# A change to a kernel

A Trainium2 kernel in raw Bass. Each change is traced through the code before it is run; then its result is given, and at the end why.

## The inputs

From the reference program:

~~~python
D_MODEL = 1024
BATCH = 1
SEQ = 512
DEPTH = 2
N_A_LAYERS = DEPTH // 2
N_B_LAYERS = DEPTH - N_A_LAYERS
EXPAND = 2
D_A = EXPAND * D_MODEL
POOL_WINDOWS = (2, 4, 8, 16)
N_POOL_GROUPS = len(POOL_WINDOWS)
POOL_GW = D_A // N_POOL_GROUPS
ATTN_PAIRS = ((128, 1), (512, 4), (2048, 16))
N_GROUPS = len(ATTN_PAIRS)
N_HEADS = 16
HEAD_DIM = D_MODEL // N_HEADS
D_B = N_HEADS * HEAD_DIM
BLK = 128
DN_ALPHA = (2 * DEPTH) ** 0.25
DN_BETA = (8 * DEPTH) ** -0.25
LN_EPS = 1e-5
NEG_INF = -1e30
DEPTH_2 = 1
MIX_W = 1024
CONV_K = 3
CONV_GROUPS = 8
HEAD_DIM_2 = 64
N_KV = 4
HPG = N_HEADS // N_KV
KV_W = N_KV * HEAD_DIM_2
L_CMP = 32
STRIDE_CMP = 16
CMP_HIDDEN = 128
L_SEL = 64
N_SEL_BLOCKS = 16
WINDOW = 512
Q_BLOCK = 16
CHUNK = 128
GM_GROUPS = 8
GM_GW = MIX_W // GM_GROUPS
N_BRANCH = 3
EPS = 1e-6
NEG = -1e30
A_OFF = 0
A_COLS = 4 * MIX_W
B_OFF = A_OFF + A_COLS
B_COLS = 2 * MIX_W + 6 * KV_W + 3 * N_HEADS
C_OFF = B_OFF + B_COLS
C_COLS = 3 * MIX_W
G_OFF = C_OFF + C_COLS
def setup_inputs(seed=0):
    out = dict(first_inputs(seed))
    for name, value in second_inputs(seed + 1).items():
        if name != "x":
            out[name + "_2"] = value
    for name, value in third_inputs(seed + 2).items():
        if name != "x":
            out[name + "_3"] = value
    return out
def setup_inputs(seed=0):
    import zlib
    import numpy as np
    out = dict(_drawn_inputs(seed))
    spreads = {}
    factors = {'norm2_w_3': 3.184}
    for name, (base, spread) in spreads.items():
        noise = np.random.default_rng([zlib.crc32(name.encode()), seed]).standard_normal(out[name].shape)
        drawn = base * np.exp(spread * noise) if base else spread * noise
        out[name] = __import__('jax').numpy.asarray(drawn.astype(out[name].dtype))
    for name, factor in factors.items():
        out[name] = (out[name] * factor).astype(out[name].dtype)
    return out
~~~

## The kernel

This version passes the check below. Parts that the changes do not touch are left out, as marked.

~~~python
import math
import numpy as np
import concourse.bass as bass
from concourse import mybir
from contextlib import ExitStack
F32 = mybir.dt.float32
F32R = mybir.dt.float32r
ACT = mybir.ActivationFunctionType
ALU = mybir.AluOpType
AX = mybir.AxisListType
P = 128
S = 512
D = 1024
KT = D // P
DEPTH = 2
ALPHA = (2 * DEPTH) ** 0.25
LN_EPS = 1e-5
EPS = 1e-6
NH, HD, NG = 16, 64, 3
RING = 8
# ... lines 21 to 26 left out
CTX = 256
CH = 128
LEVELS = 7
EARLY = 6
MOD_FIRST = 8
EARLY_G2 = 6
KEPT = 16
KEPT_FIRST = 20
# ... lines 35 to 46 left out
    at, out = 0, {}
# ... lines 48 to 55 left out
def hybrid_jobs():
    pre = [(n, i) for n in ("kc", "vc", "ks", "kw") for i in range(2)] + [("v", q) for q in range(4)]
# ... lines 58 to 60 left out
    slots = []
# ... lines 62 to 90 left out
def build(nc, d, out_t):
# ... lines 92 to 94 left out
    with ctx:
# ... lines 96 to 109 left out
        def sem(name):
            phase_sems.append(nc.alloc_semaphore(name=name))
            return phase_sems[-1]
# ... lines 113 to 128 left out
        psum = ctx.enter_context(nc.psum_tensor("psum", [P, 8, S], F32))
# ... lines 130 to 136 left out
        def tiles(t0, n):
            return arena[:, t0 * S:(t0 + n) * S].rearrange("p (k n) -> p k n", n=S)
# ... lines 139 to 143 left out
        mean_d = ccol("mean_d", 0, P)
        mean_h = ccol("mean_h", 0, P)
        w_in = [lasting(f"w_in{s}") for s in range(RING)]
        w_used = lasting("w_used")
# ... lines 148 to 152 left out
        bk_free = [lasting(f"bk_free{b}") for b in range(8)]
# ... lines 154 to 159 left out
        def bank_take(pe, b):
            if bk_uses[b]:
                pe.wait_ge(bk_free[b], bk_uses[b])
            bk_uses[b] += 1
        def stay_busy(pe, b, n):
            bank_take(pe, b)
            for i in range(n):
                last = nc.tensor.matmul(psum[:, b], mean_d, con[:, 0:S], start=True, stop=True)
            last.then_inc(bk_free[b], 1)
# ... lines 169 to 189 left out
        def keep_high(act, t, j, hi, hi_in, kept):
            act.wait_ge(w_in[t % RING], 16 * (t // RING + 1))
            if j >= len(hi):
                act.wait_ge(kept, 32 * (j - len(hi) + 1))
# ... lines 194 to 200 left out
        def keep_store(sp, t, j, hi, lo_in, kept, to):
            sp.wait_ge(lo_in, j + 1)
            sp.dma_start(half_store[to, 0], hi[j % len(hi)].bitcast(F32)).then_inc(kept, 16)
            sp.dma_start(half_store[to, 1], lo_part(t).bitcast(F32)).then_inc(kept, 16)
        def halve_tiles(pool, t0, n, by_act=()):
            highs = 0
            for t in range(t0, t0 + n):
                i = split_no[t]
                src = ring[:, t % RING * 1024:(t % RING + 1) * 1024]
# ... lines 210 to 212 left out
                else:
# ... lines 214 to 216 left out
                    if t == 0:
# ... lines 218 to 222 left out
                        nc.gpsimd.tensor_scalar(hi_part(t)[:, 256:], src[:, 256:], 1.0, 1.0, ALU.mult, ALU.mult)
                        pool.drain()
                        nc.gpsimd.tensor_tensor(lo_part(t)[:, 256:], src[:, 256:], hi_part(t)[:, 256:].bitcast(F32),
                                                ALU.subtract)
                        pool.drain().then_inc(w_split, 1)
                        continue
                    nc.gpsimd.tensor_scalar(hi_part(t), src, 1.0, 1.0, ALU.mult, ALU.mult)
                    pool.drain()
                nc.gpsimd.tensor_tensor(lo_part(t), src, hi_part(t).bitcast(F32), ALU.subtract)
                pool.drain().then_inc(w_split, 1)
        def parts_of(t, width=P):
            return (w.rearrange("p (b m) -> p b m", m=width) for w in (hi_part(t), lo_part(t)))
        def three(out, w_hi, w_lo, a_hi, a_lo, start, stop):
# ... lines 236 to 242 stand in the diff
                bank_take(pe, bank)
            for k in range(KT):
                if lo_sem is not None:
                    pe.wait_ge(lo_sem, k0 + k + 1)
                if kept is not None and k == KT - 1:
# ... lines 248 to 253 stand in the diff
            for t, bank in jobs:
                pe.wait_ge(w_split, split_no[t] + 1)
                bank_take(pe, bank)
                parts.append((bank, *parts_of(t)))
            for k in range(KT):
                pe.wait_ge(lo_sem, k + 1)
                for i, (bank, w_hi, w_lo) in enumerate(parts):
                    last = three(psum[:, bank], w_hi[:, k], w_lo[:, k], hi[k], lo[k], k == 0, k == KT - 1)
# ... lines 262 to 265 left out
        m2_row_in, m2_turned, c_in = lasting("m2_row_in"), lasting("m2_turned"), lasting("c_in")
        mod2 = small[:, 16:40].rearrange("p (m i) -> p m i", i=1)
        mod3 = small[:, 88:184].rearrange("p (m i) -> p m i", i=2)
        c2, c3 = (vecs[:, 256 * i:256 * (i + 1)].rearrange("p (k i) -> p k i", i=32) for i in range(2))
        b_ada = par[:, PCOL["b_ada"]:PCOL["b_ada"] + 24]
        def strip_product(vec, k, bank, w):
# ... lines 272 to 297 stand in the diff
                            pe.wait_ge(a_sem, KT)
                        w_hi, w_lo = parts_of(w0)
                        bank_take(pe, m % 4)
# ... lines 301 to 361 stand in the diff
                low(KT - 1)
# ... lines 363 to 391 stand in the diff
                t = t0 + q
                pe.wait_ge(w_in[t % RING], 16 * (t // RING + 1))
                for kk in range(2):
                    k = 2 * q + kk
                    last = strip_product(vec, k, bank, wide(t % RING)[:, kk])
                last.then_inc(w_used, 1)
        def mod_row(act, t0, row, bank, row_in):
            act.wait_ge(w_used, t0 + 4)
            nc.scalar.activation(row, psum[:, bank], ACT.Copy).then_inc(bk_free[bank], 1)
            act.drain().then_inc(row_in, 1)
        def mod_turn(pe, g, row, n_vec, bank, row_in, turned):
            pe.wait_ge(row_in, g + 1)
            bank_take(pe, bank)
            for m in range(4):
                last = nc.tensor.matmul(psum[:, bank, n_vec * m:n_vec * (m + 1)], row[:, m * P:(m + 1) * P],
                                        ccol("strips", 0, n_vec), start=True, stop=True)
            last.then_inc(turned, 1)
# ... lines 409 to 418 left out
        def mod_out(dve, g, dst, n_vec, bias, bank, turned):
# ... lines 420 to 425 left out
            last.then_inc(bk_free[bank], 1)
        def first_block(block):
# ... lines 428 to 449 left out
            O0 = Q0 + 56 + 4 * MOD_FIRST + KEPT_FIRST
# ... lines 451 to 524 left out
            def _(dve):
# ... lines 526 to 531 left out
                for k in range(KT):
                    dve.wait_ge(x_hi_in, k + 1)
                    nc.vector.tensor_tensor(x_lo[k], x_in[:, k], x_hi[k].bitcast(F32),
                                            ALU.subtract).then_inc(x_lo_in, 1)
                def low(o):
                    dve.wait_ge(p_hi_in, o + 1)
                    nc.vector.tensor_tensor(p_lo[o], pl[:, o], p_hi[o].bitcast(F32),
                                            ALU.subtract).then_inc(p_lo_in, 1)
                dve.wait_ge(con_got, 16)
                for o in range(16):
                    dve.wait_ge(u_in, o + 1)
                    g = o // 4
                    src = ubuf[o % 2]
                    u = src
                    for level in range(g + 1):
# ... lines 547 to 549 left out
                        src = dst
# ... lines 551 to 553 left out
                    nc.vector.scalar_tensor_tensor(pl[:, o], src[:, PADS:], 1.0 / WINDOWS[g],
                                                   u[:, PADS:], ALU.mult,
                                                   ALU.subtract).then_inc(u_free, 1)
# ... lines 557 to 591 left out
            def _(dve):
                def low(o):
                    dve.wait_ge(g_hi_in, o + 1)
                    nc.vector.tensor_tensor(g_lo[o], sg[:, o], g_hi[o].bitcast(F32),
                                            ALU.subtract).then_inc(g_lo_in, 1)
# ... lines 597 to 609 left out
            h_hi, h_lo = singles(32, 8), singles(40, 8)
            h_sem = residual_norm(block, W0, 2, g_hi, g_lo, g_lo_in, x_in, tiles(24, KT), h, h_hi, h_lo,
# ... lines 612 to 624 left out
            def _(pe):
                for i in range(6):
                    g = i % 3
                    for q in range(4):
# ... lines 629 to 631 left out
                        for kk in range(2):
# ... lines 633 to 635 left out
                            for j in range(4):
# ... lines 637 to 640 left out
                                a_hi, a_lo = h_hi[k][:, cols_], h_lo[k][:, cols_]
# ... lines 642 to 654 left out
            def _(act):
                for i in range(6):
                    act.wait_ge(w_used, V0 + 4 * i + 4)
                    if i == 0:
                        act.wait_ge(m2_turned, 2)
# ... lines 660 to 669 left out
            o_hi, o_lo = singles(11, KT), singles(63, KT)
            z_b = tiles(24, KT)
# ... lines 672 to 694 left out
            o_hi_in, o_lo_in = sem("a_o_hi_in"), sem("a_o_lo_in")
# ... lines 696 to 705 left out
            def evacuate(act, p, i):
# ... lines 707 to 710 left out
                else:
                    out, src = qk_tile(p % 2, i), psum[:, b]
                    if i != 3:
                        out, src = out.rearrange("p (r n) -> p r n", r=4), src.rearrange("p (n r) -> p r n", r=4)
                    nc.scalar.activation(out, src, ACT.Copy,
                                         scale=HD ** -0.5 if i < 3 else 1.0).then_inc(bk_free[b], 1)
# ... lines 717 to 737 left out
            def _(pe):
                def qk(n):
# ... lines 740 to 744 left out
                    rows, others = slice(off, off + HD), slice(HD - off, P - off)
# ... lines 746 to 750 left out
                    for c, to in enumerate(strips):
                        k0 = P * max(0, c - 1)
# ... lines 753 to 759 left out
                def output_begin(m):
                    pe.wait_ge(w_split, split_no[O0 + m] + 1)
                    w_hi, w_lo = parts_of(O0 + m)
                    bank_take(pe, 1)
                    for k in range(KT - 1):
                        if m == 0:
                            pe.wait_ge(o_lo_in, k + 1)
# ... lines 767 to 775 left out
                for n in range(NU):
# ... lines 777 to 789 left out
                    if filler(n) is not None:
                        f = 7 * p + n % UN
                        kept = (kept_in, 32 * (keeps.index(f) + 1)) if f in keeps else None
# ... lines 793 to 819 left out
            def _(dve):
# ... lines 821 to 849 left out
                def low(p):
                    dve.wait_ge(o_hi_in, p + 1)
                    nc.vector.tensor_tensor(o_lo[p], gated[:, p], o_hi[p].bitcast(F32),
                                            ALU.subtract).then_inc(o_lo_in, 1)
                def begun(m):
                    dve.wait_ge(w_used, O0 + m + 1)
                    nc.vector.scalar_tensor_tensor(z_b[:, m], h[:, m], ALPHA, psum[:, 1], ALU.mult,
                                                   ALU.add).then_inc(bk_free[1], 1)
# ... lines 858 to 873 left out
                for b in (0, 2, 3, 4, 5, 6, 7):
                    dve.sem_inc(bk_free[b], 1)
                low(PAIRS - 1)
            @block.scalar
            def _(act):
# ... lines 879 to 883 left out
                def high(p):
                    act.wait_ge(gate_done, p + 1)
                    nc.scalar.activation(o_hi[p], gated[:, p], ACT.Copy).then_inc(o_hi_in, 1)
# ... lines 887 to 890 left out
                for n in range(NU):
# ... lines 892 to 917 left out
                    if n in mod_steps:
# ... lines 919 to 922 left out
                            act.wait_ge(pv_done, 16)
                        mod_row(act, mod_at(g), mod_row_at(g), 1, m3_row_in)
                    if n in high_at:
                        high(high_at[n])
# ... lines 927 to 942 stand in the diff
            keep_before = {post[n]: j for j, n in enumerate(keep_at)}
            with_kept = []
            for job in post:
                if job in keep_before:
# ... lines 947 to 956 stand in the diff
                t += 4 if job[0] == "mod" else 1
            END = t
            P0 = at[post[0]]
            x = tiles(0, KT)
            h = tiles(16, KT)
            h_hi, h_lo = singles(8, KT), singles(16, KT)
# ... lines 963 to 965 left out
            rows2 = [tiles(60 + i, 1)[:, 0] for i in range(2)]
# ... lines 967 to 971 left out
            sq, st = tiles(62, 2), tiles(64, 2)
# ... lines 973 to 997 left out
            rooted_s, scaled_k = sem("h_root"), sem("h_scaled")
            h_hi_in, h_lo_in = sem("h_hi_in"), sem("h_lo_in")
# ... lines 1000 to 1003 left out
            ws = arena[:, 36 * S:38 * S].rearrange("p (g i) -> p g i", i=P)
            bank_of = {job: i % 4 for i, job in enumerate(pre[:8])}
            @block.sync
            def _(sp):
                sp.dma_start(tiles(46, 1)[:, 0, 0:KT * 48], d["w_gl"]).then_inc(gl_w_in, 16)
                for i in range(2):
                    sp.dma_start(stack[i][:, 4], d["pos"][:, i * HS:(i + 1) * HS]).then_inc(pos_in, 16)
                load_tiles(sp, T0 + RING, P0 - T0)
# ... lines 1012 to 1018 stand in the diff
                pool.dma_start(rel, d["rel"]).then_inc(rel_in, 16)
                pool.dma_start(cdist, d["cmp_dist"]).then_inc(rel_in, 16)
                for job in (pre + slots)[2:] + post[0:NHI]:
                    if job[0] != "mod":
                        halve_tiles(pool, at[job], 1)
            @block.tensor
            def _(pe):
                bank_take(pe, 4)
                for k in range(KT):
# ... lines 1028 to 1042 stand in the diff
                    w_hi, w_lo = parts_of(w, S)
                    for kk in range(2):
                        k = 2 * q + kk
                        for j in range(4):
# ... lines 1047 to 1049 left out
                            nc.tensor.matmul(psum[:, 4 + j], h_hi[k][:, cols_], w_hi[:, kk], start=(k == 0), stop=False)
                            nc.tensor.matmul(psum[:, 4 + j], h_lo[k][:, cols_], w_hi[:, kk], start=False, stop=False)
                            last = nc.tensor.matmul(psum[:, 4 + j], h_hi[k][:, cols_], w_lo[:, kk], start=False,
# ... lines 1053 to 1078 left out
                for k in range(KT):
                    cols_ = slice(48 * k, 48 * (k + 1))
                    last = three(psum[0:48, 3], wgl_hi[:, cols_], wgl_lo[:, cols_], h_hi[k], h_lo[k],
                                 k == 0, k == KT - 1)
                last.then_inc(gl_done, 1)
            @block.scalar
            def _(act):
                act.wait_ge(summed_k, KT)
# ... lines 1087 to 1102 stand in the diff
                        act.drain().then_inc(pt_in, 1)
                        continue
                    both, g = stack[i // 2], i % 2 * 2
                    by_step = psum[:, b].rearrange("p (j r t) -> p t r j", r=8, t=2)
                    for rows, to, t in ((slice(0, HD), spare[0:HD, i, 0:HS], 1), (slice(HD, P), spare[HD:P, i, 0:HS], 0),
                                        (slice(0, HD), both[0:HD, g], 0), (slice(HD, P), both[HD:P, g + 1], 1)):
                        last = nc.scalar.activation(to.rearrange("p (r j) -> p r j", r=8), by_step[rows, t], ACT.Copy)
                        if t == 0 and rows.start:
# ... lines 1111 to 1123 left out
                for i in range(2):
                    nc.scalar.activation(hid[i], psum[:, i, 0:4 * N_CMP], ACT.Silu,
                                         bias=hb[:, i:i + 1]).then_inc(bk_free[i], 1)
                act.drain().then_inc(hid_in, 1)
                act.wait_ge(w_used, at["q", 0] + 1)
                nc.scalar.activation(qt[:, 0], psum[:, 7], ACT.Copy, scale=HD ** -0.5).then_inc(bk_free[7], 1)
# ... lines 1130 to 1141 left out
            def _(dve):
                for g in (2, 3):
                    mod_out(dve, g, mod2_g, 1, b_ada, 4 + g, m2_turned)
                dve.drain()
                nc.vector.scalar_tensor_tensor(a_col, mod2[:, 8:16], 1.0,
                                               par[:, PCOL["g_pre"]:PCOL["g_pre"] + 8], ALU.add, ALU.mult)
                dve.drain().then_inc(mod_ok, 1)
                dve.wait_ge(rooted_s, 1)
                def low(k):
                    dve.wait_ge(h_hi_in, k + 1)
# ... lines 1152 to 1157 stand in the diff
                        low(k - 2)
                low(KT - 2)
                low(KT - 1)
                dve.sem_inc(bk_free[4], 1)
                for g in (4, 5):
                    mod_out(dve, g, mod2_g, 1, b_ada, 1 + g, m2_turned)
# ... lines 1164 to 1166 left out
                nc.vector.tensor_tensor(wgl_lo, wgl, wgl_hi.bitcast(F32), ALU.subtract).then_inc(wgl_lo_in, 1)
# ... lines 1168 to 1200 left out
            def _(pe):
                def qk(n):
                    p, off, i, g, head = unit(n)
                    w, rows, others = P * (i + 1), slice(off, off + HD), slice(HD - off, P - off)
# ... lines 1205 to 1274 left out
            def _(act):
                def exp(n):
# ... lines 1277 to 1279 left out
                    for c, (lo, hi) in enumerate(((0, N_CMP), (32, 32 + w), (32 + w, 32 + 2 * w))):
                        nc.scalar.activation(score[b][:, lo:hi], score[b][:, lo:hi], ACT.Exp,
                                             bias=nmax[b][:, c:c + 1], accum_out=rsum[b][:, c:c + 1])
                    act.drain().then_inc(exp_done, 1)
                def evacuate(job):
# ... lines 1285 to 1298 left out
                    elif kind == "q":
                        nc.scalar.activation(qt[:, m % 2], psum[:, 7], ACT.Copy, scale=HD ** -0.5).then_inc(bk_free[7], 1)
# ... lines 1301 to 1330 left out
                for n in range(NU):
# ... lines 1332 to 1349 left out
                    if n == NU - 1:
                        for b in (3, 4, 5):
                            act.sem_inc(bk_free[b], 1)
# ... lines 1353 to 1355 left out
            def _(dve):
                dve.wait_ge(rel_in, 32)
                def front(n):
# ... lines 1359 to 1368 left out
                    nc.vector.scalar_tensor_tensor(score[b][:, 0:N_CMP], cdist[:, N_CMP * i:N_CMP * (i + 1)],
                                                   slope, psum[:, 2, 0:N_CMP], ALU.mult,
                                                   ALU.add).then_inc(qk_free, 1)
# ... lines 1372 to 1466 left out
            gv_in, var_in, root_in, gv_ready = sem("p_gv_in"), sem("p_var_in"), sem("p_root_in"), sem("p_gv_ready")
# ... lines 1468 to 1490 left out
            def _(pe):
                def kept(job):
# ... lines 1493 to 2480 left out
        def recurrent_tail(block, mod, a2, head_done, out_done, b_in, y_hi_in, sig_b0, outputs, mean_square, squares,
# ... lines 2482 to 2488 left out
            TAPS = 31
# ... lines 2490 to 2495 left out
            PE_TAPS = 9
# ... lines 2497 to 2589 left out
            def _(act):
# ... lines 2591 to 2630 left out
                for k in range(KT):
# ... lines 2632 to 2634 left out
                    nc.scalar.activation(y_hi[k], cv[:, k], ACT.Silu, scale=pcol("cv_ln_w", k),
                                         bias=pcol("cv_ln_b", k))
                    nc.scalar.activation(cv[:, k], cv[:, k], ACT.Silu, scale=pcol("cv_ln_w", k),
                                         bias=pcol("cv_ln_b", k))
# ... lines 2639 to 2726 left out
            GW, GH = 64, 8
# ... lines 2728 to 2731 left out
            h_hi, h_lo = singles(16, KT), singles(8, KT)
# ... lines 2733 to 2746 left out
            def _(dve):
# ... lines 2748 to 2775 left out
                def low2(k):
                    dve.wait_ge(h_hi_in, k + 1)
                    nc.vector.scalar_tensor_tensor(h_lo[k], h2[:, k], mod[:, 24 + k, 0:1], h_hi[k].bitcast(F32),
                                                   ALU.add, ALU.subtract).then_inc(h_lo_in, 1)
# ... lines 2780 to 2784 left out
                dve.sem_inc(bk_free[7], 1)
# ... lines 2786 to 2788 left out
            def _(act):
# ... lines 2790 to 2795 left out
                for m in range(KT):
                    act.wait_ge(x_done, m + 1)
                    if m >= 3:
                        act.wait_ge(sq_added, m - 2)
                    nc.scalar.activation(sq2[:, m % 2] if m else st2[:, 1], x[:, m], ACT.Square).then_inc(sq_done, 1)
# ... lines 2801 to 2805 left out
                nc.scalar.activation(psum[:, 7], st2[:, 0], ACT.Exp, scale=-0.5).then_inc(root2, 1)
                for k in range(KT):
                    act.wait_ge(scaled2, k + 1)
                    nc.scalar.activation(h_hi[k], h2[:, k], ACT.Identity, bias=mod[:, 24 + k, 0:1]).then_inc(h_hi_in, 1)
            acc2 = [psum[:, 6], psum[:, 7]]
            pre = tiles(72, 2)
# ... lines 2812 to 2827 left out
            def _(act):
                act.wait_ge(grids_zero, 1)
                def gelu(f):
                    act.wait_ge(f_conv, f + 1)
                    nc.scalar.activation(ge[:, f % 2], pre[:, f % 2], ACT.Gelu,
                                         bias=pcol("ffn_b", f)).then_inc(f_gelu, 1)
# ... lines 2834 to 2857 left out
            def _(dve):
                def conv(f):
                    dve.wait_ge(u_in, f + 1)
                    for t in range(9):
                        src = grid[f % 3][:, t // 3:t // 3 + GH, t % 3:t % 3 + GW]
# ... lines 2863 to 2880 left out
                def low(f):
                    dve.wait_ge(gt_hi_in, f + 1)
                    nc.vector.tensor_tensor(t_lo[f], gt[:, f], t_hi[f].bitcast(F32),
                                            ALU.subtract).then_inc(gt_lo_in, 1)
# ... lines 2885 to 2890 left out
                dve.sem_inc(bk_free[6], 1)
                dve.sem_inc(bk_free[7], 1)
# ... lines 2893 to 2897 left out
            def _(pe):
# ... lines 2899 to 2916 left out
                nc.tensor.matmul(psum[:, 7], mean_d, sq3[:, (KT - 1) % 2], start=False, stop=True).then_inc(o_sum, 1)
            @block.vector
            def _(dve):
                for m in range(KT):
# ... lines 2921 to 2925 left out
                    nc.vector.scalar_tensor_tensor(x[:, m], psum[:, m % 4], mod[:, 40 + m, 0:1], x[:, m],
                                                   ALU.mult, ALU.add).then_inc(bk_free[m % 4], 1)
# ... lines 2928 to 2934 left out
            def _(act):
                for m in range(FT):
                    high_of(act, D0 + m)
                for m in range(KT):
# ... lines 2939 to 2941 left out
                    nc.scalar.activation(sq3[:, m % 2] if m else st3[:, 1], x[:, m], ACT.Square).then_inc(o_sq, 1)
# ... lines 2943 to 2948 left out
                nc.scalar.activation(st3[:, 1], st3[:, 0], ACT.Exp, scale=-0.5).then_inc(o_root, 1)
# ... lines 2950 to 2967 left out
        def recurrent_block(block, n_lo_in, kept_in):
            hn = tiles(8, KT)
            mod = small[:, 88:184].rearrange("p (m i) -> p m i", i=2)
# ... lines 2971 to 2973 left out
        block = next_block()
        norm_sems = first_block(block)
        block, n_lo_in, kept_in = hybrid_block(block, *norm_sems)
# ... lines 2977 to 2995 left out
def host(inp):
    a = {k: np.asarray(v) for k, v in inp.items()}
    pair = np.stack([blocks(a["w_in_a"][0][:, :2048]), blocks(a["w_in_a"][0][:, 2048:])], axis=1)
    ws = [pair.reshape(-1, P, 1024)]
    g = a["w_grp_a"][0].reshape(4, 4, P, 4, P).transpose(0, 3, 1, 2, 4).reshape(8, 8, P, P)
    ws += [g.transpose(0, 2, 1, 3).reshape(8, P, 1024), blocks(a["w_out_a"][0])]
    mod = wide_blocks(a["w_mod_3"][0])
    wb, wk = a["w_in_b"][0], a["w_kv"]
    ws += [wide_blocks(wk[:, 3072 + 1024 * i + at:3072 + 1024 * i + at + 512]) for at in (0, 512) for i in range(3)]
    kept = blocks(np.concatenate([a["w_in_3"][0][:, i * D + m * P:i * D + (m + 1) * P] for m in range(KT)
# ... lines 3006 to 3009 left out
        at = P * pr
# ... lines 3011 to 3020 left out
    ada = wide_blocks(a["w_ada_2"][0])
    out_b = blocks(a["w_out_b"][0])
    ws = ws[:3] + [ada[0:8]] + ws[3:] + [out_b[:EARLY], a["w_out_b"][0][None, 7 * P:], out_b[EARLY:], ada[8:16]]
# ... lines 3024 to 3029 left out
    kept = np.concatenate([a["w_in_3"][0][:, i * D + m * P:i * D + (m + 1) * P] for m in range(KT) for i in (0, 4)],
# ... lines 3031 to 3034 left out
    kind = {"kc": blocks(w[:, kv:kv + 256]), "vc": blocks(w[:, kv + 256:kv + 512]),
# ... lines 3036 to 3041 left out
            "br1": blocks(a["w_br_2"][0, 1][perm]), "br2": blocks(a["w_br_2"][0, 2]),
            "gv": wide_blocks(w[:, c0 + D:c0 + 2 * D]), "u": blocks(w[:, c0:c0 + D]), "keep": blocks(kept),
            "gz": blocks(w[:, c0 + 2 * D:c0 + 3 * D]), "o": blocks(a["w_out_2"][0])}
    pre, slots, post = hybrid_jobs()
# ... lines 3046 to 3053 stand in the diff
        "w_gl": gl.reshape(KT, P, 48).transpose(1, 0, 2).reshape(P, -1),
        "w_ck1": a["w_ck1_2"][0], "w_cv1": a["w_cv1_2"][0],
        "w_c2": np.concatenate([a["w_ck2_2"][0], a["w_cv2_2"][0]], axis=1),
# ... lines 3057 to 3068 left out
    part = [w[:, i * D:(i + 1) * D] for i in range(9)]
# ... lines 3070 to 3072 left out
    kind = {"g": blocks(part[7]), "y": blocks(a["w_hg_out_3"][0]), "a": blocks(part[5]), "b": blocks(part[6]),
            "c": blocks(part[8])}
# ... lines 3075 to 3139 left out
~~~

## The check

Each version is built for the chip and then run in the instruction-level simulator with its race detector on. The run must end, and the outputs must be finite and agree with the reference within bounds. A version can fail by a data race, a semaphore race, a deadlock, NaN or inf, wrong values, a read of memory that it has not written, or a refusal by the build. The simulator fills memory that was never written with NaN and refuses most reads of bytes that still belong to an earlier tile.

## Change 1, to the kernel above

~~~diff
--- before.py
+++ after.py
@@ -236,7 +236,7 @@
             nc.tensor.matmul(out, w_hi, a_hi, start=start, stop=False)
             nc.tensor.matmul(out, w_hi, a_lo, start=False, stop=False)
             return nc.tensor.matmul(out, w_lo, a_hi, start=False, stop=stop)
-        def tile_columns(pe, t, bank, hi, lo, k0=0, n_k=KT, lo_sem=None, kept=None):
+        def tile_columns(pe, t, bank, hi, lo, k0=0, n_k=KT, lo_sem=None, kept=None, midway=None):
             pe.wait_ge(w_split, split_no[t] + 1)
             w_hi, w_lo = parts_of(t)
             if k0 == 0:
@@ -248,6 +248,8 @@
                     pe.wait_ge(*kept)
                 last = three(psum[:, bank], w_hi[:, k], w_lo[:, k], hi[k0 + k], lo[k0 + k],
                              k0 + k == 0, k0 + k == n_k - 1)
+                if midway is not None and k == 3:
+                    midway()
             last.then_inc(w_used, 1 if kept is None else 2)
         def tiles_together(pe, jobs, hi, lo, lo_sem):
             parts = []
@@ -272,26 +274,42 @@
             s = slice(32 * (k % 4), 32 * (k % 4) + 32)
             return nc.tensor.matmul(psum[s, bank], vec[:, k], w, start=(k < 4), stop=(k >= 4), skip_group_check=True)
         def residual_norm(block, w0, per_out, a_hi, a_lo, a_sem, resid, z, h, h_hi, h_lo, sq0, scale_of,
-                          bias_of, name, rows, begun=0, then=None):
-            sq, st = tiles(sq0, 2), tiles(sq0 + 2, 2)
+                          bias_of, name, rows, begun=0, square_next=None):
+            st = tiles(sq0 + 2, 2)
+            sq = [tiles(t, 1)[:, 0] for t in (50, 51, 52, 53, sq0, sq0 + 1)]
+            sq_sum, shift_sq = (tiles(t, 1)[:, 0] for t in (54, 55))
+            HELD = 4
             n_w = 1 + KT - begun if begun else KT * per_out
             t_mod = w0 + n_w
-            rest_done, z_added = sem(name + "rest_done"), sem(name + "z_added")
+            second_bank = 4 if square_next is None else 2
+            rest_done, held_in, late_in = sem(name + "rest_done"), sem(name + "held"), sem(name + "late")
+            sq_added, sq_total = sem(name + "sq_added"), sem(name + "sq_total")
+            centre_in, shift_in, shift_sq_in = sem(name + "centre"), sem(name + "shift"), sem(name + "shift_sq")
+            power_in, var_in = sem(name + "power"), sem(name + "var")
+            centred, squared = sem(name + "centred"), sem(name + "squared")
+            rooted_s, scaled_k = sem(name + "rooted"), sem(name + "scaled")
+            h_hi_in, h_lo_in, h_in = sem(name + "h_hi"), sem(name + "h_lo"), sem(name + "h")
+            last_shifts = []
             def tiles_used(m):
                 return w0 + (1 + max(0, m + 1 - begun) if begun else (m + 1) * per_out)
-            z_done, centred, squared = sem(name + "z_done"), sem(name + "centred"), sem(name + "squared")
-            mean_done, summed_k = sem(name + "mean_done"), sem(name + "summed")
-            rooted_s, scaled_k = sem(name + "rooted"), sem(name + "scaled")
-            h_hi_in, h_lo_in = sem(name + "h_hi"), sem(name + "h_lo")
             @block.sync
             def _(sp):
                 load_tiles(sp, w0 + RING, n_w + 8)
             @block.gpsimd
             def _(pool):
                 halve_tiles(pool, w0, n_w)
+                for k in range(1, KT - 1):
+                    pool.wait_ge(squared, k + 1)
+                    nc.gpsimd.tensor_tensor(sq_sum, sq[0] if k == 1 else sq_sum, sq[k % 6], ALU.add)
+                    pool.drain().then_inc(sq_added if k < KT - 2 else sq_total, 1)
             @block.tensor
             def _(pe):
+                def held_mean():
+                    bank_take(pe, 4)
+                    pe.wait_ge(held_in, 1)
+                    nc.tensor.matmul(psum[:, 4], mean_d, st[:, 1], start=True, stop=True).then_inc(centre_in, 1)
                 for m in range(KT):
+                    midway = held_mean if m == KT - 2 else None
                     if m < begun:
                         if m == 0:
                             pe.wait_ge(w_split, split_no[w0] + 1)
@@ -301,61 +319,94 @@
                         three(psum[:, m % 4], w_hi[:, m], w_lo[:, m], a_hi[KT - 1], a_lo[KT - 1], True,
                               True).then_inc(rest_done if m < begun - 1 else w_used, 1)
                     elif begun:
-                        tile_columns(pe, w0 + 1 + m - begun, m % 4, a_hi, a_lo)
+                        tile_columns(pe, w0 + 1 + m - begun, m % 4, a_hi, a_lo, midway=midway)
                     else:
                         for part in range(per_out):
                             tile_columns(pe, w0 + m * per_out + part, m % 4, a_hi, a_lo, part * KT,
-                                         per_out * KT, a_sem if m == 0 else None)
-                bank_take(pe, 4)
-                pe.wait_ge(z_added, 1)
-                nc.tensor.matmul(psum[:, 4], mean_d, st[:, 1], start=True, stop=False)
-                pe.wait_ge(z_done, KT)
-                nc.tensor.matmul(psum[:, 4], mean_d, z[:, KT - 1], start=False, stop=True).then_inc(mean_done, 1)
+                                         per_out * KT, a_sem if m == 0 else None,
+                                         midway=midway if part == 0 else None)
+                bank_take(pe, 7)
+                pe.wait_ge(late_in, 1)
+                nc.tensor.matmul(psum[:, 7], mean_d, st[:, 1], start=True, stop=False)
+                pe.wait_ge(centred, KT)
+                nc.tensor.matmul(psum[:, 7], mean_d, z[:, KT - 1], start=False, stop=True).then_inc(shift_in, 1)
+                bank_take(pe, 5)
+                pe.wait_ge(sq_total, 1)
+                nc.tensor.matmul(psum[:, 5], mean_d, sq_sum, start=True, stop=False)
+                pe.wait_ge(squared, KT)
+                nc.tensor.matmul(psum[:, 5], mean_d, sq[(KT - 1) % 6], start=False, stop=True).then_inc(power_in, 1)
                 pe.wait_ge(c_in, 1)
                 mod_group(pe, t_mod, c2, 6)
-                bank_take(pe, 5)
-                for k in range(KT):
-                    pe.wait_ge(squared, k + 1)
-                    nc.tensor.matmul(psum[:, 5], mean_d, sq[:, k % 2], start=(k == 0),
-                                     stop=(k == KT - 1)).then_inc(summed_k, 1)
-                mod_group(pe, t_mod + 4, c2, 7)
-                if then is not None:
-                    mod_group(pe, t_mod + 8, c2, 0)
-                else:
-                    stay_busy(pe, 0, 4)
+                mod_group(pe, t_mod + 4, c2, second_bank)
+                if square_next is None:
+                    stay_busy(pe, 0, 1)
             @block.vector
             def _(dve):
-                for m in range(KT):
+                def finish(m):
+                    if begun and m < begun - 1:
+                        dve.wait_ge(rest_done, m + 1)
+                    else:
+                        dve.wait_ge(w_used, tiles_used(m))
                     if m < begun:
-                        if m < begun - 1:
-                            dve.wait_ge(rest_done, m + 1)
-                        else:
-                            dve.wait_ge(w_used, tiles_used(m))
                         nc.vector.tensor_tensor(z[:, m], z[:, m], psum[:, m % 4], ALU.add).then_inc(bk_free[m % 4], 1)
                     else:
-                        dve.wait_ge(w_used, tiles_used(m))
                         nc.vector.scalar_tensor_tensor(z[:, m], resid[:, m], ALPHA, psum[:, m % 4],
                                                        ALU.mult, ALU.add).then_inc(bk_free[m % 4], 1)
-                    dve.drain().then_inc(z_done, 1)
-                    if 1 <= m < KT - 1:
-                        nc.vector.tensor_tensor(st[:, 1], st[:, 1] if m > 1 else z[:, 0], z[:, m], ALU.add)
-                        dve.drain()
-                    if m == KT - 2:
-                        dve.sem_inc(z_added, 1)
-                dve.wait_ge(mean_done, 1)
-                for k in range(KT):
-                    nc.vector.tensor_tensor(z[:, k], z[:, k], psum[:, 4], ALU.subtract).then_inc(centred, 1)
-                dve.drain().then_inc(bk_free[4], 1)
-                dve.wait_ge(rooted_s, 1)
+                def centre(k):
+                    nc.vector.scalar_tensor_tensor(z[:, k], psum[:, 4], -KT / HELD, z[:, k], ALU.mult,
+                                                   ALU.add).then_inc(centred, 1)
+                def unshift(k):
+                    nc.vector.tensor_tensor(z[:, k], z[:, k], psum[:, 7], ALU.subtract)
+                def scale(k):
+                    nc.vector.scalar_tensor_tensor(z[:, k], z[:, k], scale_of(k), psum[:, 5], ALU.mult,
+                                                   ALU.mult).then_inc(scaled_k, 1)
                 def low(k):
                     if h_lo is None:
                         return
                     dve.wait_ge(h_hi_in, k + 1)
                     nc.vector.tensor_tensor(h_lo[k], h[:, k], h_hi[k].bitcast(F32),
                                             ALU.subtract).then_inc(h_lo_in, 1)
+                finish(0)
+                for m in range(1, HELD):
+                    finish(m)
+                    dve.drain()
+                    nc.vector.tensor_tensor(st[:, 1], st[:, 1] if m > 1 else z[:, 0], z[:, m], ALU.add)
+                dve.drain().then_inc(held_in, 1)
+                for m in range(HELD, KT - 2):
+                    finish(m)
+                dve.drain()
+                dve.wait_ge(centre_in, 1)
+                for k in range(KT - 2):
+                    centre(k)
+                finish(KT - 2)
+                dve.drain()
+                centre(KT - 2)
+                nc.vector.tensor_tensor(st[:, 1], z[:, HELD], z[:, HELD + 1], ALU.add)
+                nc.vector.scalar_tensor_tensor(z[:, KT - 1], psum[:, 4], -KT / (HELD * ALPHA), resid[:, KT - 1],
+                                               ALU.mult, ALU.add).then_inc(bk_free[4], 1)
+                dve.drain()
+                nc.vector.tensor_tensor(st[:, 1], st[:, 1], z[:, KT - 2], ALU.add).then_inc(late_in, 1)
+                dve.wait_ge(w_used, tiles_used(KT - 1))
+                nc.vector.scalar_tensor_tensor(z[:, KT - 1], z[:, KT - 1], ALPHA, psum[:, (KT - 1) % 4],
+                                               ALU.mult, ALU.add).then_inc(centred, 1)
+                dve.drain().then_inc(bk_free[(KT - 1) % 4], 1)
+                dve.wait_ge(shift_in, 1)
+                dve.wait_ge(squared, KT)
+                unshift(0)
+                unshift(1)
+                dve.wait_ge(power_in, 1)
+                dve.wait_ge(shift_sq_in, 1)
+                nc.vector.tensor_tensor(psum[:, 5], psum[:, 5], shift_sq, ALU.subtract).then_inc(var_in, 1)
+                unshift(2)
+                unshift(3)
+                dve.drain()
+                dve.wait_ge(rooted_s, 1)
                 for k in range(KT):
-                    nc.vector.scalar_tensor_tensor(z[:, k], z[:, k], scale_of(k), psum[:, 5], ALU.mult,
-                                                   ALU.mult).then_inc(scaled_k, 1)
+                    if k == KT // 2:
+                        dve.drain().then_inc(bk_free[7], 1)
+                    scale(k)
+                    if k + 4 < KT:
+                        unshift(k + 4)
                     if k >= 2:
                         low(k - 2)
                 low(KT - 2)
@@ -363,29 +414,38 @@
                 dve.sem_inc(bk_free[5], 1)
             @block.scalar
             def _(act):
+                def shifted(k):
+                    nc.scalar.activation(h[:, k], z[:, k], ACT.Identity, bias=bias_of(k)).then_inc(h_in, 1)
                 nc.scalar.preload_act_table_set(LN_EXP)
                 for k in range(KT):
                     act.wait_ge(centred, k + 1)
-                    if k >= 2:
-                        act.wait_ge(summed_k, k - 1)
-                    nc.scalar.activation(sq[:, k % 2], z[:, k], ACT.Square).then_inc(squared, 1)
-                act.wait_ge(summed_k, KT)
+                    if k >= 6:
+                        act.wait_ge(sq_added, k - 5)
+                    nc.scalar.activation(sq[k % 6], z[:, k], ACT.Square).then_inc(squared, 1)
+                act.wait_ge(shift_in, 1)
+                nc.scalar.activation(shift_sq, psum[:, 7], ACT.Square).then_inc(shift_sq_in, 1)
+                act.wait_ge(var_in, 1)
                 nc.scalar.activation(st[:, 0], psum[:, 5], ACT.Ln, bias=ccol("eps_ln"))
                 act.drain()
                 nc.scalar.activation(psum[:, 5], st[:, 0], ACT.Exp, scale=-0.5).then_inc(rooted_s, 1)
                 mod_row(act, t_mod, rows[0], 6, m2_row_in)
-                for k in range(KT):
-                    act.wait_ge(scaled_k, k + 1)
-                    if h_hi is not None:
+                if square_next is None:
+                    for k in range(KT):
+                        act.wait_ge(scaled_k, k + 1)
                         nc.scalar.activation(h_hi[k], z[:, k], ACT.Identity, bias=bias_of(k))
-                    nc.scalar.activation(h[:, k], z[:, k], ACT.Identity, bias=bias_of(k))
-                    act.drain().then_inc(h_hi_in, 1)
-                    if then is not None:
-                        then(act, k)
-                mod_row(act, t_mod + 4, rows[1], 7, m2_row_in)
-                if then is not None:
-                    mod_row(act, t_mod + 8, rows[2], 0, m2_row_in)
-            return h_lo_in
+                        nc.scalar.activation(h[:, k], z[:, k], ACT.Identity, bias=bias_of(k))
+                        act.drain().then_inc(h_hi_in, 1)
+                    mod_row(act, t_mod + 4, rows[1], second_bank, m2_row_in)
+                else:
+                    for k in range(KT):
+                        act.wait_ge(scaled_k, k + 1)
+                        square_next(act, k, z[:, k], bias_of(k))
+                        if k == 1:
+                            mod_row(act, t_mod + 4, rows[1], second_bank, m2_row_in)
+                        if k >= 2 and k < KT - 1:
+                            shifted(k - 2)
+                    last_shifts.append((h_in, shifted))
+            return h_lo_in if square_next is None else last_shifts[0]
         def mod_group(pe, t0, vec, bank):
             bank_take(pe, bank)
             for q in range(4):
@@ -927,16 +987,16 @@
                 high(PAIRS - 1)
             pre_squared, pre_summed = sem("h_sq"), sem("h_sum")
             pre_sq = tiles(62, 2)
-            def pre_square(act, k):
+            def pre_square(act, k, src, bias):
                 if k >= 2:
                     act.wait_ge(pre_summed, k - 1)
-                nc.scalar.activation(pre_sq[:, k % 2], h[:, k], ACT.Square).then_inc(pre_squared, 1)
-            residual_norm(block, O0 + EARLY, 1, o_hi, o_lo, o_lo_in, h, z_b, h, None, None, 56,
+                nc.scalar.activation(pre_sq[:, k % 2], src, ACT.Square, bias=bias).then_inc(pre_squared, 1)
+            x_in_place, shifted = residual_norm(block, O0 + EARLY, 1, o_hi, o_lo, o_lo_in, h, z_b, h, None, None, 56,
                           lambda k: pcol("ln_g", 8 + k), lambda k: pcol("ln_b", 8 + k), "l2_",
-                          [tiles(i, 1)[:, 0] for i in (48, 49, 60)], EARLY, pre_square)
+                          [tiles(i, 1)[:, 0] for i in (48, 49)], EARLY, pre_square)
             w_at[0] = O0 + 17
-            return pre_squared, pre_summed
-        def hybrid_block(block, squared, summed_k):
+            return pre_squared, pre_summed, x_in_place, shifted
+        def hybrid_block(block, squared, summed_k, x_in_place, shifted):
             T0 = w_at[0]
             pre, slots, post = hybrid_jobs()
             keep_at = [5 + 27 * j // 8 for j in range(KEPT)]
@@ -947,10 +1007,13 @@
                     with_kept.append(("keep", keep_before[job]))
                 with_kept.append(job)
             jobs = pre + slots + with_kept
-            at, t = {}, T0 + 8
+            at, t = {}, T0 + 4
+            LAST_G = T0 + 6
             for job in jobs:
                 if job is None:
                     continue
+                if t == LAST_G:
+                    t += 4
                 at[job] = t
                 if job[0] not in ("mod", "keep"):
                     to_split(t, 1)
@@ -1012,7 +1075,7 @@
             @block.gpsimd
             def _(pool):
                 halve_tiles(pool, at[pre[0]], 2)
-                pool.wait_ge(squared, KT)
+                pool.wait_ge(x_in_place, KT)
                 for i, name in enumerate(("w_ck1", "w_cv1")):
                     pool.dma_start(w1[i], d[name].rearrange("(l d) m -> d l m", d=P)).then_inc(w1_in, 16)
                 pool.dma_start(w2, d["w_c2"]).then_inc(w2_in, 16)
@@ -1028,15 +1091,18 @@
                     pe.wait_ge(squared, k + 1)
                     nc.tensor.matmul(psum[:, 4], mean_d, sq[:, k % 2], start=(k == 0),
                                      stop=(k == KT - 1)).then_inc(summed_k, 1)
-                for g in (2, 3):
-                    mod_turn(pe, g, tiles(46 + g, 1)[:, 0], 1, 4 + g, m2_row_in, m2_turned)
-                mod_group(pe, T0 + 4, c2, 5)
-                stay_busy(pe, 3, 3)
+                    if k == 3:
+                        for g in (2, 3):
+                            mod_turn(pe, g, tiles(46 + g, 1)[:, 0], 1, 4 + g, m2_row_in, m2_turned)
+                mod_group(pe, T0, c2, 0)
+                stay_busy(pe, 3, 2)
                 tiles_together(pe, [(at[job], bank_of[job]) for job in pre[:2]], h_hi, h_lo, h_lo_in)
-                for g in (4, 5):
-                    mod_turn(pe, g, rows2[g - 4], 1, 1 + g, m2_row_in, m2_turned)
-                for job in pre[2:8]:
+                mod_group(pe, LAST_G, c2, 5)
+                for i, job in enumerate(pre[2:8]):
                     tile_columns(pe, at[job], bank_of[job], h_hi, h_lo)
+                    if i == 0:
+                        for g in (4, 5):
+                            mod_turn(pe, g, rows2[g - 4], 1, 1 + g, m2_row_in, m2_turned)
                 for q in range(4):
                     w = at["v", q]
                     pe.wait_ge(w_split, split_no[w] + 1)
@@ -1087,16 +1153,19 @@
                 nc.scalar.activation(st[:, 0], psum[:, 4], ACT.Ln, bias=ccol("eps"))
                 act.drain()
                 nc.scalar.activation(psum[:, 4], st[:, 0], ACT.Exp, scale=-0.5).then_inc(rooted_s, 1)
+                mod_row(act, T0, rows2[0], 0, m2_row_in)
                 act.wait_ge(mod_ok, 1)
                 for k in range(KT):
                     act.wait_ge(scaled_k, k + 1)
                     nc.scalar.activation(h_hi[k], h[:, k], ACT.Identity, bias=mod2[:, k:k + 1]).then_inc(h_hi_in, 1)
-                mod_row(act, T0 + 4, rows2[1], 5, m2_row_in)
+                    if k < 3:
+                        shifted(5 + k)
+                mod_row(act, LAST_G, rows2[1], 5, m2_row_in)
                 act.wait_ge(gl_w_in, 16)
                 nc.scalar.activation(wgl_hi, wgl, ACT.Copy).then_inc(wgl_hi_in, 1)
                 for i, job in enumerate(pre[:8]):
                     b = bank_of[job]
-                    act.wait_ge(w_used, max(at[job], T0 + 1) + 1)
+                    act.wait_ge(w_used, at[job] + 1)
                     if i >= 4:
                         nc.scalar.activation((ks if i < 6 else kw)[:, i % 2], psum[:, b],
                                              ACT.Copy).then_inc(bk_free[b], 1)
@@ -1152,6 +1221,8 @@
                     nc.vector.scalar_tensor_tensor(h_lo[k], h[:, k], mod2[:, k:k + 1], h_hi[k].bitcast(F32),
                                                    ALU.add, ALU.subtract).then_inc(h_lo_in, 1)
                 for k in range(KT):
+                    if k >= 5:
+                        dve.wait_ge(x_in_place, k + 1)
                     nc.vector.scalar_tensor_tensor(h[:, k], x[:, k], a_col[:, k:k + 1], psum[:, 4], ALU.mult,
                                                    ALU.mult).then_inc(scaled_k, 1)
                     if k >= 2:
@@ -3046,8 +3117,8 @@
     with_kept = list(post)
     for j in reversed(range(KEPT)):
         with_kept.insert(5 + 27 * j // 8, ("keep", j))
-    ws = [ada[16:24]] + [mod[4 * m:4 * m + 4] if c == "mod" else kind[c][m:m + 1]
-                         for c, m in pre + slots + with_kept]
+    ws = [mod[4 * m:4 * m + 4] if c == "mod" else kind[c][m:m + 1] for c, m in pre + slots + with_kept]
+    ws = [ada[16:20]] + ws[:2] + [ada[20:24]] + ws[2:]
     gl = w[:, kv + 1536 + D:c0]
     second = ws
     extra = {
~~~

### Trace

1. Hunks in order.
- `tile_columns`: new `midway` hook, called after the k == 3 matmuls.
- `residual_norm` head: `sq` becomes six tiles (50–53, sq0, sq0+1), `sq_sum` is tile 54, `shift_sq` is tile 55, new semaphores, `second_bank` 4 or 2.
- Pool: running adds into `sq_sum`; `squared`, `sq_added`, `sq_total`.
- PE: `held_mean` in bank 4, shift mean in bank 7, power in bank 5, `mod_group` into banks 6 and `second_bank`.
- DVE: `finish`, `centre`, `unshift`, `scale`; banks 4, 5, 7.
- ACT: squares, `shift_sq` read from bank 7, Ln/Exp, `mod_row`, `shifted`, `h_in`.
- Second call: `pre_square` reads `z` with a bias; `h_in` is returned as `x_in_place`.
- Hybrid: `T0 + 4`, `LAST_G`, pool wait, `mod_turn` moved, `mod_row` at T0 on bank 0, `shifted(5 + k)`, DVE wait on `x_in_place`.
- Host: `ada[16:20]`, two jobs, `ada[20:24]`.

2. Is the arithmetic kept? `held_mean` gives `mean_d` times z0+..+z3, and `-KT / HELD` = −2 turns it into a per-token estimate c. The true mean of the centred tiles is mean_d·Σ(z_k − c) over k = 0..7. The part for k = 0..3 is held − 4·c/8 with c = 2·held, which is 0. So the shift needs only k = 4..7, which is `st[:, 1]` = z4+z5+z6 plus the z7 matmul. z7 = ALPHA·(resid7 − 2·held/ALPHA) + psum[:, 3], already centred. Variance is power − shift², and `eps_ln` is still added in Ln. The values agree.

3. `centred` counts: `centre(0..5)` give 1..6, `centre(6)` gives 7, the z7 op gives 8. ACT waits k+1, PE waits 8. Do the DVE read-after-write pairs have drains? The Trainium skill, VectorE: DVE Perf Modes, warns that a same-engine read-after-write needs a semaphore or an intervening op. `finish(m)` is followed by `dve.drain()`; for m = 2, 3 that drain also covers the previous add into `st[:, 1]`. The add z4+z5 follows the drain after `finish(KT - 2)`. A drain stands before `st + z6`, and it also covers `centre(6)` and the first z7 write. Each pair is closed.

4. Overwrite of `st[:, 1]` after PE read it: DVE has passed `centre_in`, which the held matmul raises on completion. Closed.

5. Pool sums: k = 1..5 raise `sq_added` to 1..5, k = 6 raises `sq_total`. ACT k = 6 overwrites `sq[0]` after `sq_added` ≥ 1 (the k = 1 add read sq0, sq1); k = 7 overwrites `sq[1]` after ≥ 2. PE reads `sq[7 % 6]` = `sq[1]` after `squared` ≥ 8. `pool.drain()` separates the in-place adds. Operands are SBUF only. Is there a cycle through the pool? `halve_tiles` needs no DVE progress in the printed lines, and it comes first. None found. Whether tiles 50–55 are free in both calls depends on layouts in left-out lines.

6. PE and DVE cycle? `held_mean` at m = 6 waits `held_in` = finish(0..3), which needs only PE m ≤ 3. `bank_take(m % 4)` for m = 6 needs finish(2); m = 7 needs finish(3). In the second call m = 6 ≥ `begun` = 6, so `tile_columns` carries the hook. Bank 4 is released by the first z7 op, its last reader, before `mod_group(..., 4)` takes it. No cycle.

7. Bank 7 after `shift_in`. The ACT lines are `act.wait_ge(shift_in, 1)` then `nc.scalar.activation(shift_sq, psum[:, 7], ACT.Square)`. The DVE lines are `dve.wait_ge(shift_in, 1)`, `dve.wait_ge(squared, KT)`, `unshift(0)`, `unshift(1)`, each reading `psum[:, 7]`, and only afterwards `dve.wait_ge(shift_sq_in, 1)`. Does anything order ACT's read against `unshift(0)` and `unshift(1)`? `squared` reaches 8 on the square that precedes the bank 7 read in ACT's queue. From that moment ACT is released by `shift_in` and DVE by the same value. ACT has no wait on DVE between the two instructions, and DVE's wait on `shift_sq_in` comes two instructions late. Both read all 128 partitions of bank 7. The Trainium skill, PSUM — Partial Sum Buffer, states that two engines on one bank and quadrant at once raise a collision, ScalarE read with VectorE read included, with wrong data for the readers. The accesses are unordered on every schedule, in both calls, and first in the call with `sq0` near line 610. This is a bank conflict by the printed lines. `unshift(2)` onward follows `shift_sq_in` and is safe.

8. Bank 5: PE raises `power_in`, DVE subtracts in place with one PSUM input and an fp32 write, then `var_in`, ACT Ln, drain, Exp, `rooted_s`, DVE `scale`. The chain is complete. `unshift(k)` writes z after `squared` ≥ 8 and `shift_in`. `scale(0..3)` follow a drain; `unshift(4..7)` are issued at k = 0..3 and drained at k = 4, which also releases bank 7. Closed.

9. `h_in`: k = 2..6 call `shifted(0..4)`, giving 5. The hybrid loop adds `shifted(5..7)`, giving 6..8. DVE waits k+1 for k ≥ 5, and `shifted(5)` needs only hybrid `scaled_k` ≥ 1. At k = 2 `low(0)` needs `h_hi_in` 1, which ACT gives first. No cycle. For x[0..4], `shifted(4)` precedes the Exp that raises `rooted_s` in ACT's queue, which the PSUM page calls strict FIFO. Whether `h_in` survives as a phase semaphore, and whether `x` is the earlier `h`, is decided in left-out lines.

10. `m2_row_in`: rows 48 and 49 are written at counts 3 and 4. `mod_turn` g = 3 at k == 3 waits for 4; that `mod_row` sits after `square_next(1)`, before squares 2 and 3, and PE ran its `mod_group` earlier. Square 2 waits `pre_summed` ≥ 1, available after PE k = 0. g = 4 and 5 wait for 5 and 6, from the `mod_row` calls at T0 and `LAST_G`. Bank 0 is freed by the first before `tiles_together` takes it. No hang follows.

11. Tile numbering: `t_mod` = O0+6+3, plus 8 = O0+17 = T0. Mod at T0..T0+3, pre[0..1] at T0+4 and T0+5, `LAST_G` = T0+6..T0+9, pre[2] at T0+10. The host order and PE's `w_used` order match this. The total stays 8 mod tiles.

12. Weighing. The arithmetic, counts and waits close, apart from step 7. The unordered ScalarE and VectorE reads of bank 7 are certain in the program on every schedule and are met in the first layer norm. Below that rank possible overlaps of tiles 50–55, which the printed lines do not decide. A pass would need the detector to accept two readers on one bank. The forecast is a data race through a PSUM bank conflict.

Verdict before the run: it fails with a data race (chance of passing: 33 in 100).

### Result

The version failed with a data race.

~~~text
PsumBankConflict: PSUM bank conflict (core 0): DVE READ(psum) and the earlier Activation READ(psum) both use PSUM bank 7, partitions 0-31, and nothing orders them: the earlier instruction is Activation instruction #83 and engine DVE is only synchronized with Activation instructions through #82.
Prior Instruction I-2770 : ACT Activation wait:S[l1_shift]>=1 out=[dt.float32@arena_set+28160:[[43008, 128], [1, 512]]] in=[dt.float32@psum_set+3584:[[4096, 128], [1, 512]], 0, 1, 0] func=ActivationFunctionType.Square  update:S[l1_shift_sq]++1
Current Instruction I-2709 : DVE TensorTensor wait:S[l1_squared]>=8 out=[dt.float32@arena_set+12288:[[43008, 128], [1, 512]]] in=[dt.float32@arena_set+12288:[[43008, 128], [1, 512]], dt.float32@psum_set+3584:[[4096, 128], [1, 512]]] op=AluOpType.subtract 
~~~

## Trying a fix

Step 7 found it: the ACT Square waiting on `l1_shift` is the bank 7 read into `shift_sq`, and the DVE subtract waiting on `l1_squared` is `unshift(0)`. The repair must put DVE's wait on `shift_sq_in` before its first bank 7 read, covering both calls.

~~~diff
--- before.py
+++ after.py
@@ -393,8 +393,8 @@
                 dve.wait_ge(shift_in, 1)
                 dve.wait_ge(squared, KT)
+                dve.wait_ge(shift_sq_in, 1)
                 unshift(0)
                 unshift(1)
                 dve.wait_ge(power_in, 1)
-                dve.wait_ge(shift_sq_in, 1)
                 nc.vector.tensor_tensor(psum[:, 5], psum[:, 5], shift_sq, ALU.subtract).then_inc(var_in, 1)
                 unshift(2)
~~~

Every DVE read of bank 7 now follows ACT's completed square, and ACT touches the bank no more in this norm. The square needs only `shift_in` and ACT's earlier squares, none of which needs `unshift`, so no cycle arises. No count or tile changes. The remaining risk is a fault hidden behind the first one: overlap of tiles 50 to 55, or the hybrid block's left-out uses of the new semaphores and banks. That risk is moderate. Chance of passing: 77 in 100.

The patched version passed the check.

The pass confirms that ordering `unshift(0)` and `unshift(1)` behind the ScalarE square closes the conflict, and that the simulator finds no second fault; the patched version was not run on a chip. The patch cures the fault, because ScalarE raises `shift_sq_in` when its own bank 7 read completes. It gives up only the overlap of that read with the two subtracts; the rest of the change stays.

## Why change 1 failed

The deciding rule comes from the Trainium skill, PSUM — Partial Sum Buffer: two engines must not use one bank and quadrant at once, even when both only read.

Before the change VectorE alone read the mean in bank 4, and its reads of bank 5 waited for `rooted_s`, which ScalarE raises after its own accesses there.

A chip would be harmed where the reads overlap: that page reports status 1004 and wrong data for colliding readers.

The trace in hindsight. The forecast was right, and step 7 decided it.

Step 9 ordered `shifted(4)` before `rooted_s` by queue order. Step 2 assumed the value of `mean_d`; step 5 (tiles 50–55, waits inside `halve_tiles`), step 9 (`h_in`, `x`) and step 10 (earlier `m2_row_in` counts) rested on left-out lines.

The patched version keeps all of these unchanged and passed, so those doubts are settled for the simulator. The message settles step 12's doubt: the detector refuses two unordered readers of one bank.

To carry over. When a change makes two engines access one PSUM bank and quadrant, reads included, check that a chain of waits puts one engine's access after the completion of the other's, directly or through other instructions. A wait by both on the same producer does not order the two against each other.
